# A change to a kernel

A Trainium2 kernel in raw Bass. Each change is traced through the code before it is run; then its result is given, and at the end why.

## The inputs

From the reference program:

~~~python
D_MODEL = 1024
BATCH = 1
SEQ = 512
DEPTH = 2
CHUNK = 64
Q_BLOCK = 128
EPS = 1e-6
MLA_HEADS = 6
MLA_Q_RANK = 256
MLA_KV_RANK = 128
MLA_NOPE = 64
MLA_ROPE = 32
MLA_V = 64
ROPE_THETA = 10000.0
DIFF_HEADS = 6
DIFF_QK = 32
DIFF_V = 2 * DIFF_QK
CH_HEADS = 4
CH_HD = 64
CH_LEFT = 8
CH_BAND = (CH_LEFT + 1) * CHUNK
REL_MAX = 256
N_REL = REL_MAX + CHUNK
MLA_WIDTH = MLA_HEADS * MLA_V
DIFF_WIDTH = DIFF_HEADS * DIFF_V
CH_WIDTH = CH_HEADS * CH_HD
MIX_WIDTH = MLA_WIDTH + DIFF_WIDTH + CH_WIDTH
IN_MLA = MLA_Q_RANK + MLA_KV_RANK + MLA_ROPE
IN_DIFF = 2 * DIFF_HEADS * 2 * DIFF_QK + DIFF_HEADS * DIFF_V
IN_CH = 3 * CH_WIDTH
IN_WIDTH = IN_MLA + IN_DIFF + IN_CH
D_FF = 2816
CONV_W = 3
HEAD_DIM = 64
ROT_DIM = HEAD_DIM // 4
ROPE_THETA_2 = 500000.0
A_Q_HEADS = 8
A_KV_HEADS = 2
A_WINDOW = 128
B_GROUPS = ((128, 1), (512, 4), (2048, 16))
N_B_GROUPS = 3
B_HEADS_PER_GROUP = 4
D_FF_2 = 4 * D_MODEL
PLE_DIM = 256
N_BRANCHES = 2
LN_EPS = 1e-5
B_W = B_HEADS * HEAD_DIM
def setup_inputs(seed=0):
    out = dict(first_inputs(seed))
    for name, value in second_inputs(seed + 1).items():
        if name != "x":
            out[name + "_2"] = value
    return out
def setup_inputs(seed=0):
    import zlib
    import numpy as np
    out = dict(_drawn_inputs(seed))
    spreads = {}
    factors = {'attn_norm': 3.848,
     'mla_q_norm': 8.0,
     'mla_kv_norm': 5.795,
     'diff_norm': 24.944,
     'mla_out_norm': 23.451,
     'chunk_out_norm': 26.044,
     'ffn_norm': 7.211,
     'ffn_conv_b': 6.729,
     'final_norm': 82.061,
     'b_gate_2': 114.825,
     'a_sink_2': 200.0,
     'b_ple_gate_2': 5.865}
    for name, (base, spread) in spreads.items():
        noise = np.random.default_rng([zlib.crc32(name.encode()), seed]).standard_normal(out[name].shape)
        drawn = base * np.exp(spread * noise) if base else spread * noise
        out[name] = __import__('jax').numpy.asarray(drawn.astype(out[name].dtype))
    for name, factor in factors.items():
        out[name] = (out[name] * factor).astype(out[name].dtype)
    return out
~~~

## The kernel

This version passes the check below. Parts that the changes do not touch are left out, as marked.

~~~python
import math
from contextlib import ExitStack
import numpy as np
import concourse.bass as bass
from concourse import mybir
F32 = mybir.dt.float32
F32R = mybir.dt.float32r
I32 = mybir.dt.int32
U8 = mybir.dt.uint8
ALU = mybir.AluOpType
ACT = mybir.ActivationFunctionType
AX = mybir.AxisListType
P = 128
S = 512
NTB = S // P
D = 1024
NC_ = D // P
# ... lines 18 to 20 left out
UNIT = 1024
RING = 4
# ... lines 23 to 25 left out
CH_H, CH_HD, CHUNK, REL_MAX = 4, 64, 64, 256
FF1, FF1_C = 2816, 22
FF1_GROUPS = (8, 8, 6)
A_QH, A_KVH, HD = 8, 2, 64
B_G, B_HG = 3, 4
B_RES = (1, 4, 4)
# ... lines 32 to 47 left out
        _at += _w
N_ALL = _at
# ... lines 50 to 57 stand in the diff
ITEM_AT = {24: "Q0", 25: "K0", 26: "Q1", 27: "V0", 28: "V1", 29: "Q2", 30: "Q3", 31: "K1", 32: "Q4", 33: "Q5", 34: "K2",
           35: "V2", 36: "V3"}
# ... lines 60 to 64 left out
BANK = []
# ... lines 66 to 68 left out
USE = [BANK[:_i].count(BANK[_i]) for _i in range(len(BANK))]
# ... lines 70 to 73 left out
        self.sink = self.on = self.chunks = self.root = self.mean = self.back = self.sd = self.var = self.sums = self.aux = self.quarter = self.pair = 0
# ... lines 75 to 77 left out
    at = [k * its // (4 * n_tiles) for k in range(4 * n_tiles)]
# ... lines 79 to 81 left out
        self.maps, self.n, self.kind, self.scale, self.vs = maps, n, kind, scale, vs
        self.base, self.oc, self.qb, self.first, self.last = base, oc, qb, first, last
        self.more = more
def build(nc, xt, weights, cols, k1, k2, relb, pos_row, pos_col, pt, out):
    ctx = ExitStack()
    with ctx:
        sem = lambda n: ctx.enter_context(nc.semaphore(n))
# ... lines 89 to 104 left out
        raw = [place(f"w_raw{i}", [P, UNIT], F32, take(4096)) for i in range(RING)]
        whi = [place(f"w_hi{i}", [P, UNIT], F32R, take(4096)) for i in range(RING)]
        wlo = [place(f"w_lo{i}", [P, UNIT], F32R, take(4096)) for i in range(RING)]
        sq = [place(f"sq{i}", [P, S], F32, take(KB2)) for i in range(4)]
        rx = place("rx", [P, S], F32, take(KB2))
        tmp = [place(f"tmp{i}", [P, S], F32, take(KB2)) for i in range(3)]
        col_at = take(4 * N_COLS)
        col = place("col", [P, N_COLS], F32, col_at)
        small = place("small", [P, 320], F32, take(4 * 320))
# ... lines 114 to 116 left out
        bias = place("bias", [P, CH_H, S], F32, tab_at)
# ... lines 118 to 120 left out
        kc2 = place("kc2", [P, N_K2 + N_ALL - N_COLS], F32, tab_at)
# ... lines 122 to 126 left out
        own = start + size - own_at
# ... lines 128 to 162 left out
        aq = [c_(f"aq{i}", [P, S]) for i in range(4)]
        bq = [c_(f"bq{i}", [P, S]) for i in range(6)]
        bk = [c_(f"bk{i}", [P, S]) for i in range(6)]
        O2 = carve(own_at, own_at + own)
        ak = [O2(f"ak{i}", [P, S]) for i in range(2)]
        rowt = O2("rowt", [P, S])
# ... lines 169 to 173 left out
        ohi = O2m("ohi", [P, 6, S], F32R)
        olo = O2m("olo", [P, 6, S], F32R)
# ... lines 176 to 178 left out
        O2p = carve(own_at, own_at + own)
        praw = O2p("praw", [P, 2, S])
# ... lines 181 to 187 stand in the diff
        ngm = lambda s: small[:, 16 + s % 16:17 + s % 16]
        rsum = lambda s: small[:, 32 + s % 16:33 + s % 16]
        rinv2 = lambda s: small[:, 48 + s % 16:49 + s % 16]
        rinv = lambda k: rinvs[:, k:k + 1]
        esk = lambda s: small[:, 64 + s % 16:65 + s % 16]
# ... lines 193 to 200 stand in the diff
        fac = small[:, 240:272]
        rstx = small[:, 288:292]
# ... lines 203 to 209 stand in the diff
            c = COL[name, layer] + j
            if c < N_COLS:
# ... lines 212 to 219 left out
        d_free = [sem(f"d_free{i}") for i in range(4)]
# ... lines 221 to 227 left out
        val_ready = sem("val_ready")
        hi_ready = sem("hi_ready")
        lo_ready = sem("lo_ready")
        sq_ready = sem("sq_ready")
        sq_used = sem("sq_used")
# ... lines 233 to 255 left out
        kcopy = sem("kcopy")
        s_done = sem("s_done")
        s_free = sem("s_free")
        ngm_ready = sem("ngm_ready")
        exp_done = sem("exp_done")
        p_ready = sem("p_ready")
# ... lines 262 to 275 stand in the diff
            own_square = sq[(NC_ + (2 * NC_ + 3) * l + 3) % 4][:, :].rearrange("p (q c) -> p q c", q=NTB)
            own_query = dq[0][:, :].rearrange("p (q c) -> p q c", q=NTB)
            return ([own_square, vd[:, :, 0:P], vd[:, :, P:2 * P]], [vd[:, :, 2 * P:3 * P], vm[:, :, 0:P], vm[:, :, P:2 * P]],
                    [own_query, vc[:, :, 0:P]])
        def tasks_1(b, l):
            d, c_, m_ = [], [], []
# ... lines 282 to 304 left out
            for h in range(MLA_H):
                for qb in range(NTB):
                    n = P * (qb + 1)
                    after = [tile_1(l, f"K{h // 2}"), tile_1(l, f"Q{h}")] if qb == 0 else []
                    more = dict(kcopy=6 * l + 1 + h) if qb == 0 else {}
                    m_.append(Task([(mq[b][h][:, qb * P:(qb + 1) * P], mk[b][h][:, 0:n])], n, "norm", MLA_QK ** -0.5,
                                   [vm[:, kb, h * 64:h * 64 + 64] for kb in range(qb + 1)],
                                   0, None, qb, False, False, add=kc1[:, S - n:S], after=after,
# ... lines 313 to 318 stand in the diff
                for qb in range(NTB):
                    k0, k1_ = max(qb - 1, 0), min(qb + 2, NTB)
                    n = P * (k1_ - k0)
                    off = P if qb == 0 else 0
# ... lines 323 to 329 stand in the diff
                    for qb in range(NTB):
                        k0, k1_ = (max(qb - 1, 0), min(qb + 2, NTB)) if g == 0 else (qb, qb + 1)
                        n = P * (k1_ - k0)
                        off = P if g == 0 and qb == 0 else 0
                        at = K2[f"w{g}"] + off
                        r = slice(64 * (h % 2), 64 * (h % 2) + 64)
                        c = 2 * g + h // 2
# ... lines 337 to 344 stand in the diff
        TASKS.update({("2", l): tasks_2(l) for l in range(L)})
        for kind in ("diff", "norm"):
            for e, t in enumerate(t for l in range(L) for t in TASKS["1", l] if t.kind == kind):
                t.more["e"] = e + 1
        SLOT_TASK, counts = {}, (0, 0, 0)
        for ts in TASKS.values():
            for t in ts:
# ... lines 352 to 358 stand in the diff
            return lambda i: (mk[b][2:6] + mq[b][2:4], mq[b][4:6]) if i < EARLY else (pr[a], pT[a])
        def slots_2(i):
            return pr2, pT2
        QUARTERS = {it: 2 for it in range(24)}
        QUARTERS.update({12: 0, 13: 4, 14: 4, 15: 0})
# ... lines 364 to 372 stand in the diff
            def first_unit(s):
                sp.dma_start(raw[s][:, :], weights[s]).then_inc(w_loaded[s], 16)
# ... lines 375 to 417 left out
        def _(pe):
# ... lines 419 to 543 left out
            def quarters(n, src):
                for _ in range(n):
                    tile_part(q.unit % 4, BANK[q.tile], src, q.quarter % 4)
                    q.quarter += 1
# ... lines 548 to 559 left out
            def attention_1(ts, slots, fill):
                n = len(ts)
                on0 = q.on
                for it in range(-1, n + 3):
# ... lines 564 to 569 left out
                        for tile_n in t.more.get("after", ()):
# ... lines 571 to 591 left out
                    if 0 <= it - 3 < n:
# ... lines 593 to 599 left out
                        last.then_inc(pv_done, 1)
                q.on += n
            def turn_chunk(l, src, c):
# ... lines 603 to 605 left out
                else:
                    pe.wait_ge(lo_ready, q.chunk + c - 3)
                q.chunks += 1
                pe.wait_ge(on_scaled, q.chunks)
# ... lines 610 to 660 stand in the diff
            pe.wait_ge(par_in, 48)
            keep_busy(3, kc1[:, 0:S])
            for l in range(L):
                a, b = in_buf[l], 1 - in_buf[l]
                A, B = (hi[a], lo[a]), (hi[b], lo[b])
# ... lines 666 to 746 left out
            def factor_from_row():
# ... lines 748 to 757 left out
                keep_busy(2, kc2[:, K2["cos"]:K2["cos"] + S])
# ... lines 759 to 768 stand in the diff
            def layer_norm(x_sem, x_count):
# ... lines 770 to 773 left out
                nc.tensor.matmul(ps[:, 6, :], avg, x[:, NC_ - 1, :], start=False, stop=True).then_inc(mean_ready, 1)
# ... lines 775 to 781 stand in the diff
                need = q.chunk
                q.chunk += NC_
                dense(5, A, NC_, need)
                values(4, 2, 384, A, need, natural)
                values(4, 2, 512, A, need, by4)
# ... lines 787 to 811 stand in the diff
                    tile(q.unit % 4, BANK[q.tile], 0, P, P, M, range(4), None, q.unit + 1, USE[q.tile]).then_inc(part_done, 1)
                    q.tile += 1
                    tile(q.unit % 4, BANK[q.tile], 4 * P, P, P, M, (4, 5), None, q.unit + 1, USE[q.tile]).then_inc(w_used, 1)
# ... lines 815 to 839 left out
        def _(dve):
# ... lines 841 to 843 left out
            def link(ins):
                step[0] += 1
                ins.then_inc(dve_step, 1)
                dve.wait_ge(dve_step, step[0])
# ... lines 848 to 858 left out
            def low(src, dst, i):
                dve.wait_ge(hi_ready, q.chunk + 1)
                V.tensor_tensor(dst[1][:, i, :], src, dst[0][:, i, :].bitcast(F32), ALU.subtract).then_inc(lo_ready, 1)
                q.chunk += 1
# ... lines 863 to 918 left out
            def attention_1(ts, slots, lam, side):
                n = len(ts)
                on0 = q.on
                for it in range(n + 4):
# ... lines 923 to 948 left out
                    if own:
                        i, t = it - 4, ts[it - 4]
                        dve.wait_ge(pv_done, t.id + 1)
                        dve.wait_ge(rinv_ready, on0 + i + 1)
                        link(V.tensor_scalar(t.more["out"], ps[:, TO_BANK[i % 3], 0:64], rinv(t.more["ss"]), None, ALU.mult))
                    if 1 <= it <= n:
                        t = ts[it - 1]
                        V.reciprocal(rinv(t.more["ss"]), rsum(t.s0)).then_inc(rinv_ready, 1)
                    if own:
                        if ts[i].more["e"] > 1:
                            dve.wait_ge(on_ready, ts[i].more["e"] - 1)
                        V.tensor_tensor_reduce(out=ps[:, TO_BANK[i % 3], 64:128], in0=ps[:, TO_BANK[i % 3], 0:64], in1=ts[i].more["out"], scale=1.0,
                                               scalar=0.0, op0=ALU.mult, op1=ALU.add,
# ... lines 962 to 1000 stand in the diff
            swap16 = list(range(16, 32)) + list(range(16))
            swap8 = list(range(8, 16)) + list(range(8)) + list(range(16, 32))
            def distances():
# ... lines 1004 to 1008 left out
                for qb in range(NTB):
                    off, n = P * (qb * (qb + 1) // 2), P * (qb + 1)
                    V.tensor_scalar(dist[:, off:off + n], posf[:, 0:n], pci[:, qb:qb + 1], None, ALU.subtract).then_inc(tab_ready, 1)
# ... lines 1012 to 1057 left out
            for l in range(L):
                a, b = in_buf[l], 1 - in_buf[l]
                A, B = (hi[a], lo[a]), (hi[b], lo[b])
# ... lines 1061 to 1241 left out
            A, B = (hi[0], lo[0]), (hi[1], lo[1])
# ... lines 1243 to 1271 left out
            for l in range(L):
                def rope_tile(dst, r):
# ... lines 1274 to 1278 left out
                    V.tensor_tensor(tmp[2][:, :], ps[:, bank, :], cos2, ALU.mult).then_inc(free(), 1)
# ... lines 1280 to 1288 left out
                def dilated(it):
# ... lines 1290 to 1326 stand in the diff
                    for k in range(2):
                        dve.wait_ge(gate_ready, 2 * NC_ * l + 2 * c + k + 1)
# ... lines 1329 to 1331 left out
                    for k in (2, 1):
                        dve.wait_ge(d_free[BANK[q.tile - k]], USE[q.tile - k] + 1)
                    V.tensor_tensor(o[:, :], o[:, :], tmp[2][:, :], ALU.add).then_inc(val_ready, 1)
# ... lines 1335 to 1375 left out
        def _(act):
# ... lines 1377 to 1383 left out
            def high(src, dst, i, **kw):
                A_(dst[0][:, i, :], src, ACT.Identity if kw else ACT.Copy, **kw).then_inc(hi_ready, 1)
# ... lines 1386 to 1432 left out
            def attention_1(ts, slots, side):
                n = len(ts)
                on0 = q.on
                for it in range(n + 3):
# ... lines 1437 to 1444 left out
                    if 0 <= it - 2 < n:
                        i, t = it - 2, ts[it - 2]
                        act.wait_ge(t_done, t.id + 1)
                        if t.id >= 2:
                            act.wait_ge(pv_done, t.id - 1)
                        A_(slots(i)[1][t.id % 2][:, 0:t.n], ps[:, TO_BANK[i % 3], 0:t.n], ACT.Copy).then_inc(pt_ready, 1)
                    if 0 <= it - 3 < n and ts[it - 3].kind == "diff":
                        i, t = it - 3, ts[it - 3]
                        act.wait_ge(pv_done, t.id + 1)
                        act.wait_ge(rinv_ready, on0 + i + 1)
                        o_ap, k = ps[:, TO_BANK[i % 3], 0:64], t.more["ss"]
                        A_(t.more["out"], o_ap, ACT.Copy, scale=rinv(k))
                        if t.more["e"] > 1:
                            act.wait_ge(od_ready, t.more["e"] - 1)
                        A_(ps[:, TO_BANK[i % 3], 64:128], o_ap, ACT.Square, scale=rinv(k),
# ... lines 1460 to 1501 stand in the diff
            act.dma_start(bias[:, 2:4, :], relb[0][:, 2:4, :]).then_inc(aux_in, 16)
            R = slice(64, 96)
            tabs = 0
            kr = tmp[1]
            for l in range(L):
                a, b = in_buf[l], 1 - in_buf[l]
                A, B = (hi[a], lo[a]), (hi[b], lo[b])
# ... lines 1509 to 1533 left out
                def side(it):
                    if l == 0 and it == 3:
                        act.wait_ge(tab_ready, tabs + 1)
                        A_(sin1[R, :], sin1[R, :], ACT.Sin).then_inc(tab_act, 1)
                        A_(cos1[R, :], cos1[R, :], ACT.Sin).then_inc(tab_act, 1)
                    elif it == FULL_END[FULL.index("cc2")] + 2:
                        for i in range(3):
                            act.wait_ge(*landed(f"cc{i}"))
                            square(cc[i][:, :])
                    elif it == AT_STATS + 1:
                        act.wait_ge(*landed("stats"))
                        root(2)
                    elif it == AT_SPREAD + 2:
                        q.bcd += 1
                        act.wait_ge(bc_used, q.bcd)
                        high(mval[0][:, :], (mhi, mlo), 0)
                        for i in (1, 2):
                            act.wait_ge(*landed(f"sp{i - 1}"))
                            high(mval[i][:, :], (mhi, mlo), i)
                        q.norm += 1
                    elif it - 1 in ITEM_AT:
                        name = ITEM_AT[it - 1]
                        kind, j, bank = name[0], int(name[1]), bank_of(name)
                        if name == "V3":
                            act.wait_ge(w_used, q.unit + len(FULL) + 3)
                        else:
                            q.part += 1
                        if kind in "KV" and name != "V3":
                            act.wait_ge(part_done, q.part)
                        if kind == "K":
                            A_(mk[b][2 * j][0:64, :], ps[0:64, bank, :], ACT.Copy)
                            A_(mk[b][2 * j + 1][0:64, :], ps[64:128, bank, :], ACT.Copy).then_inc(freed(name), 1)
                        elif kind == "V":
                            A_(vm[:, j, :], ps[:, bank, 0:384], ACT.Copy).then_inc(freed(name), 1)
                    elif it == AT_FACTOR:
                        q.var += 1
                        act.wait_ge(var_ready, q.var)
                        A_(fac[:, 0:28], fac[:, 0:28], ACT.Sqrt).then_inc(sd_ready, 1)
                    if it in (AT_KR + 2, 28):
                        if it == AT_KR + 2:
                            act.wait_ge(rope_done, l + 1)
                        for h in ((0, 1), (2, 3, 4, 5))[it == 28]:
                            A_(mk[b][h][64:128, :], kr[64:128, :], ACT.Copy).then_inc(kcopy, 1)
# ... lines 1577 to 1627 left out
            A, B = (hi[0], lo[0]), (hi[1], lo[1])
# ... lines 1629 to 1642 left out
            for l in range(L):
# ... lines 1644 to 1647 left out
                A_(ak[1][64:128, :], ak[0][0:64, :], ACT.Copy).then_inc(kcopy, 1)
# ... lines 1649 to 1652 left out
                def gate(j):
                    tile_ready()
                    A_(gate_s[j][:, :], ps[:, BANK[q.tile], :], ACT.Identity,
                       bias=pcol("b_gate", l, 8 * (j % 2) + j // 2)).then_inc(free(), 1)
                def gates(it):
                    for j in range(N_GATE):
# ... lines 1659 to 1685 stand in the diff
                    for k in range(2):
# ... lines 1687 to 1723 left out
        at = 0
# ... lines 1725 to 1810 left out
def constants():
# ... lines 1812 to 1825 left out
    k2 = np.zeros((P, N_K2), np.float32)
# ... lines 1827 to 1829 left out
    c1 = np.arange(P)[None]
# ... lines 1831 to 1834 left out
    cos, sin = np.cos(ang.astype(np.float64)).T, np.sin(ang.astype(np.float64)).T
    k2[:, K2["cos"]:K2["cos"] + S] = 1
# ... lines 1837 to 1849 stand in the diff
    from concourse.bass_utils import run_bass_kernel_spmd
    a = {k: np.asarray(v) for k, v in inputs.items()}
    k1, k2 = constants()
# ... lines 1853 to 1871 left out
~~~

## The check

Each version is built for the chip and then run in the instruction-level simulator with its race detector on. The run must end, and the outputs must be finite and agree with the reference within bounds. A version can fail by a data race, a semaphore race, a deadlock, NaN or inf, wrong values, a read of memory that it has not written, or a refusal by the build. The simulator fills memory that was never written with NaN and refuses most reads of bytes that still belong to an earlier tile.

## Change 1, to the kernel above

~~~diff
--- before.py
+++ after.py
@@ -50,8 +50,8 @@
 N_COLS = COL["b_gate", 0]
 K1 = dict(mask=0, ident=512, halves=640, ones=642, inv=643, sign=644, qs=645)
 N_K1 = 648
-K2 = dict(wa=0, w0=384, w1=768, w2=896, cos=1024, sin=1536, sel=2048, avg=2304, eps=2432)
-N_K2 = 2434
+K2 = dict(wa=0, w0=384, w1=768, w2=896, cos=1024, sin=1536, own=2048, avg=2560, eps=2561)
+N_K2 = 2563
 ORDER_1 = ["cq0", "ck0", "cc0", "cc1", "cc2", "dq1", "stats", "dk1", "kr", "sp0", "sp1", "dq2", "dk2", "cq1", "ck1",
            "Q0", "K0", "Q1", "V0", "V1", "Q2", "Q3", "K1", "Q4", "Q5", "K2", "V2", "V3"]
 FULL = ["cq0", "ck0", "cc0", "cc1", "cc2", "dq1", "dk1", "kr", "dq2", "dk2", "cq1", "ck1"]
@@ -181,7 +181,8 @@
         phi = O2p("phi", [P, 2, S], F32R)
         plo = O2p("plo", [P, 2, S], F32R)
         ps = ctx.enter_context(nc.psum_tensor("ps", [P, 8, 512], F32))
-        S_BANK, T_BANK, O_BANK, TO_BANK, C_BANK = (4, 5, 6), (7, 0), 1, (7, 0, 1), (4, 5, 6, 7)
+        S_BANK, TO_BANK, C_BANK = (4, 5, 6), (7, 0, 1), (4, 5, 6, 7)
+        MD_BANK, W_BANK, OT_BANK = 4, 5, (6, 7, 0, 1, 4, 6)
         cv = [ps[:, 4 + i, :] for i in range(2)]
         fv = [ps[:, 6 + i, :] for i in range(2)]
         acc = ps[:, 7, :]
@@ -193,8 +194,8 @@
         var = small[:, 80:112].rearrange("p (t w) -> p t w", w=8)
         sdv = small[:, 112:144].rearrange("p (t w) -> p t w", w=8)
         rst = small[:, 144:176].rearrange("p (t w) -> p t w", w=8)
-        mb = small[:, 176:224].rearrange("p (g t h) -> p g t h", g=3, t=4)
-        db = small[:, 224:272].rearrange("p (g t h) -> p g t h", g=3, t=4)
+        md_all = small[:, 176:272]
+        md = md_all.rearrange("p (t s g h) -> p t s g h", t=4, s=2, g=3)
         lamt = small[:, 272:288]
         quot = lambda s: small[:, s % 16:s % 16 + 1]
         ss = small[:, 176:240]
@@ -203,7 +204,8 @@
         ident = kc1[:, K1["ident"]:K1["ident"] + P]
         ones = kc1[:, K1["ones"]:K1["ones"] + 1]
         halves = kc1[:, K1["halves"]:K1["halves"] + 2]
-        avg = kc2[:, K2["avg"]:K2["avg"] + P]
+        one_avg = kc2[:, K2["avg"]:K2["avg"] + 1]
+        avg = one_avg.to_broadcast([P, P])
         eps_of = lambda k: kc2[0:1, K2["eps"] + k:K2["eps"] + k + 1]
         root_row = tmp[2][0:1, :]
         def pcol(name, layer, j):
@@ -262,14 +264,14 @@
         t_done = sem("t_done")
         pt_ready = sem("pt_ready")
         pv_done = sem("pv_done")
-        o_free = sem("o_free")
-        row_done = sem("row_done")
-        row_ready = sem("row_ready")
+        o2_ready = sem("o2_ready")
+        ri_ready = sem("ri_ready")
+        md_turned = sem("md_turned")
+        ob_scaled = sem("ob_scaled")
+        o_turned = sem("o_turned")
         gate_ready = sem("gate_ready")
         wexp_in = sem("wexp_in")
         wexp = sem("wexp")
-        wrow = sem("wrow")
-        wbc = sem("wbc")
         o_done = sem("o_done")
         relu_done = sem("relu_done")
         def natural_out(l):
@@ -313,6 +315,9 @@
                                    out=mn[h // 2][:, qb, 64 * (h % 2):64 * (h % 2) + 64],
                                    ss=24 + 6 * qb + h, value=tile_1(l, f"V{qb}") if h == 0 else None, **more))
             return d[0:8] + c_[0:8] + d[8:24] + m_ + c_[8:16]
+        by_block = lambda t: t[:, :].rearrange("p (q c) -> p q c", q=NTB)
+        ao = [by_block(t) for t in [rowt] + aq[0:3]]
+        bo = [by_block(t) for t in [aq[3]] + bq[0:5]]
         def tasks_2(l):
             ts = []
             for h in range(A_QH):
@@ -323,7 +328,7 @@
                     kv, r = h // (A_QH // A_KVH), slice(64 * (h % 2), 64 * (h % 2) + 64)
                     ts.append(Task([(aq[h // 2][r, qb * P:(qb + 1) * P], ak[0 if kv == h % 2 else 1][r, k0 * P:k1_ * P])],
                                    n, "sink", HD ** -0.5, [v2[:, kb, kv * 64:kv * 64 + 64] for kb in range(k0, k1_)],
-                                   64 * (h % 2), aq[h // 2], qb, h % 2 == 0 and qb == 0, h % 2 == 1 and qb == NTB - 1,
+                                   0, None, qb, False, False, out=ao[h // 2][:, qb, 64 * (h % 2):64 * (h % 2) + 64], at=len(ts) + 1,
                                    add=kc2[:, K2["wa"] + off:K2["wa"] + off + n], sink=pcol("sink", l, h)))
             for g in range(B_G):
                 for h in range(B_HG):
@@ -337,8 +342,8 @@
                         vo = 128 + 256 * g + 64 * h
                         ts.append(Task([(bq[c][r, qb * P:(qb + 1) * P], bk[c][r, k0 * P:k1_ * P])], n, "raw", HD ** -0.5,
                                        [v2[:, kb, vo:vo + 64] for kb in range(k0, k1_)],
-                                       64 * (h % 2), bq[c], qb, h % 2 == 0 and qb == 0, h % 2 == 1 and qb == NTB - 1,
-                                       add=kc2[:, at:at + n], m=mb[:, g, qb, h:h + 1], d=db[:, g, qb, h:h + 1], g=g,
+                                       0, None, qb, False, False, out=bo[c][:, qb, 64 * (h % 2):64 * (h % 2) + 64],
+                                       add=kc2[:, at:at + n], m=md[:, qb, 0, g, h:h + 1], d=md[:, qb, 1, g, h:h + 1], g=g,
                                        rope=L + 17 * l + 5 + 2 * (c + 1)))
             return ts
         TASKS = {("1", l): tasks_1(1 - l % 2, l) for l in range(L)}
@@ -352,7 +357,7 @@
                 t.id, t.s0, t.p0 = counts
                 for m in range(len(t.maps)):
                     SLOT_TASK[t.s0 + m] = t.id
-                counts = (t.id + 1, t.s0 + len(t.maps), t.p0 + (t.kind in ("diff", "sink")))
+                counts = (t.id + 1, t.s0 + len(t.maps), t.p0 + (t.kind == "diff"))
         in_buf = {l: l % 2 for l in range(L)}
         def slots_1(l):
             a, b = in_buf[l], 1 - in_buf[l]
@@ -364,9 +369,18 @@
         FULL_END = [1, 3, 5, 7, 9, 11, 13, 14, 17, 19, 21, 23]
         AT_STATS, AT_SPREAD, AT_KR = 12, 15, 20
         AT_FACTOR, AT_SCALE = 60, 62
-        N_ROPE, N_GATE, N_CHAIN, N_COMBINE = 12, 10, 4, 2
+        N_ROPE, N_GATE, N_CHAIN, N_COMBINE = 12, 12, 2, 2
         FILL, FILL_END = pieces(N_ROPE + N_GATE, len(TASKS["2", 0]))
-        WBANK = (4, 5, 6, 7, 0, 1)
+        nat = ps[:, MD_BANK, 0:64].rearrange("p (t s x) -> p t s x", t=4, s=2)
+        res = ps[:, MD_BANK, 64:96].rearrange("p (t s h) -> p t s h", t=4, s=2)
+        wm = ps[:, W_BANK, 0:192].rearrange("p (o t s x) -> p o t s x", o=2, t=4, s=2)
+        ws = ps[:, W_BANK, 0:192].rearrange("p (a s g h) -> p a s g h", a=8, s=2, g=3)
+        low_m = small[:, 0:32].rearrange("p (a h) -> p a h", a=8)
+        sum_w = small[:, 32:64].rearrange("p (a h) -> p a h", a=8)
+        e_all = small[:, 80:176]
+        e_w = e_all.rearrange("p (a g h) -> p a g h", a=8, g=3)
+        z_w = ps[:, W_BANK, 320:352].rearrange("p (a h) -> p a h", a=8)
+        w_w = ps[:, W_BANK, 384:480].rearrange("p (a g h) -> p a g h", a=8, g=3)
         block = ctx.enter_context(nc.Block())
         @block.sync
         def _(sp):
@@ -610,51 +624,37 @@
                 for tb in range(NTB):
                     last = nc.tensor.transpose(ps[:, C_BANK[c % 4], tb * P:(tb + 1) * P], src[:, tb, :], ident)
                 last.then_inc(chunk_turned, 1)
-            def attention(ts, slots, fill):
+            def attention(l, ts, slots, fill):
                 n = len(ts)
                 for it in range(-1, n + 3):
                     if it + 1 < n:
                         t = ts[it + 1]
                         if t.more.get("rope"):
                             pe.wait_ge(rope_done, t.more["rope"])
-                        if t.more.get("kcopy"):
-                            pe.wait_ge(kcopy, t.more["kcopy"])
-                        for tile_n in t.more.get("after", ()):
-                            pe.wait_ge(d_free[BANK[tile_n]], USE[tile_n] + 1)
-                        for lq, rk in t.maps:
-                            if q.s >= 3:
-                                pe.wait_ge(s_free, q.s - 2)
-                            nc.tensor.matmul(ps[:, S_BANK[q.s % 3], 0:t.n], lq, rk, start=True, stop=True).then_inc(s_done, 1)
-                            q.s += 1
+                        if q.s >= 3:
+                            pe.wait_ge(s_free, q.s - 2)
+                        lq, rk = t.maps[0]
+                        nc.tensor.matmul(ps[:, S_BANK[q.s % 3], 0:t.n], lq, rk, start=True, stop=True).then_inc(s_done, 1)
+                        q.s += 1
                     if it >= 0:
                         fill(it)
                     if 0 <= it - 2 < n:
-                        t = ts[it - 2]
-                        if t.kind == "raw":
-                            pe.wait_ge(exp_done, t.s0 + len(t.maps))
-                        else:
-                            pe.wait_ge(p_ready, t.p0 + 1)
-                        if q.task >= 2:
-                            pe.wait_ge(pt_ready, q.task - 1)
+                        i, t = it - 2, ts[it - 2]
+                        pe.wait_ge(exp_done, t.s0 + 1)
+                        if i >= 3:
+                            pe.wait_ge(o2_ready, n * l + i - 2)
                         for kb in range(t.n // P):
-                            last = nc.tensor.transpose(ps[:, T_BANK[q.task % 2], kb * P:(kb + 1) * P],
-                                                       slots(it - 2)[0][t.s0 % 6][:, kb * P:(kb + 1) * P], ident)
+                            last = nc.tensor.transpose(ps[:, TO_BANK[i % 3], kb * P:(kb + 1) * P],
+                                                       slots(i)[0][t.s0 % 6][:, kb * P:(kb + 1) * P], ident)
                         last.then_inc(t_done, 1)
                         q.task += 1
                     if 0 <= it - 3 < n:
-                        t = ts[it - 3]
+                        i, t = it - 3, ts[it - 3]
                         pe.wait_ge(pt_ready, t.id + 1)
-                        if t.first and q.o:
-                            pe.wait_ge(o_free, q.o)
-                        if t.more.get("value"):
-                            pe.wait_ge(d_free[BANK[t.more["value"]]], USE[t.more["value"]] + 1)
                         for kb, v in enumerate(t.vs):
-                            last = nc.tensor.matmul(ps[t.base:t.base + 64, O_BANK, t.qb * P:(t.qb + 1) * P], v,
-                                                    slots(it - 3)[1][t.id % 2][:, kb * P:(kb + 1) * P],
+                            last = nc.tensor.matmul(ps[:, TO_BANK[i % 3], 0:64], slots(i)[1][t.id % 2][:, kb * P:(kb + 1) * P], v,
                                                     start=(kb == 0), stop=(kb == len(t.vs) - 1))
                         last.then_inc(pv_done, 1)
-                        if t.last:
-                            q.o += 1
             def keep_busy(n, rows):
                 for _ in range(n):
                     nc.tensor.matmul(ps[:, 2, :], ident, rows, start=True, stop=True)
@@ -759,10 +759,10 @@
             pe.wait_ge(r_ready, q.bca)
             pe.wait_ge(aux_in, 32 + 16 * L)
             pe.wait_ge(sq_used, q.sq + NC_ - 1)
-            nc.tensor.matmul(ps[0:1, 4, :], avg[:, 0:1], rx[:, :], start=True, stop=False)
+            nc.tensor.matmul(ps[0:1, 4, :], one_avg, rx[:, :], start=True, stop=False)
             q.sq += NC_
             pe.wait_ge(sq_ready, q.sq)
-            nc.tensor.matmul(ps[0:1, 4, :], avg[:, 0:1], sq[(q.sq - 1) % 4][:, :], start=False, stop=True).then_inc(sq_used, 1)
+            nc.tensor.matmul(ps[0:1, 4, :], one_avg, sq[(q.sq - 1) % 4][:, :], start=False, stop=True).then_inc(sq_used, 1)
             factor_from_row()
             A, B = (hi[0], lo[0]), (hi[1], lo[1])
             M = (ohi, olo)
@@ -775,7 +775,7 @@
                 for c in range(NC_):
                     q.sq += 1
                     pe.wait_ge(sq_ready, q.sq)
-                    nc.tensor.matmul(ps[0:1, 4, :], avg[:, 0:1], sq[(q.sq - 1) % 4][:, :], start=(c == 0),
+                    nc.tensor.matmul(ps[0:1, 4, :], one_avg, sq[(q.sq - 1) % 4][:, :], start=(c == 0),
                                      stop=(c == NC_ - 1)).then_inc(sq_used, 1)
                 factor_from_row()
             for l in range(L):
@@ -787,25 +787,38 @@
                 all_read()
                 pe.wait_ge(rope_done, L + 17 * l + 5)
                 pe.wait_ge(kcopy, L * 6 + 2 * (l + 1))
-                attention(TASKS["2", l], slots_2, lambda it: quarters(FILL[it], A) if it < len(FILL) else None)
-                pe.wait_ge(o_free, q.o)
-                for k, src in enumerate((mb, db)):
+                attention(l, TASKS["2", l], slots_2, lambda it: quarters(FILL[it], A) if it < len(FILL) else None)
+                pe.wait_ge(s_free, q.s)
+                pe.wait_ge(exp_done, q.s)
+                for tb in range(NTB):
+                    k = slice(32 * tb, 32 * tb + 32)
+                    for r in range(4):
+                        nc.tensor.matmul(nat[:, tb, :, :].rearrange("p s (g h) -> p s g h", g=2),
+                                         kc2[k, K2["own"] + r * P:K2["own"] + (r + 1) * P], md[k, r, :, 1:3, :],
+                                         start=(r == 0), stop=(r == 3))
+                for r in range(4):
+                    for tb in range(NTB):
+                        last = nc.tensor.matmul(res[32 * tb:32 * tb + 32, r, :, :], ident[:, r:P:4], md[:, tb, :, 0, :],
+                                                start=True, stop=True)
+                last.then_inc(md_turned, 1)
+                pe.wait_ge(o2_ready, len(TASKS["2", l]) * (l + 1))
+                for c in range(4):
+                    for tb in range(NTB):
+                        last = nc.tensor.transpose(ps[:, OT_BANK[c], tb * P:(tb + 1) * P], ao[c][:, tb, :], ident)
+                    last.then_inc(o_turned, 1)
+                oneed = q.chunk
+                quarters(4 * N_CHAIN, A)
+                for pair in range(2):
+                    bank = ps[:, OT_BANK[4 + pair], :]
+                    if pair:
+                        pe.wait_ge(lo_ready, oneed + 1)
                     for g in range(B_G):
-                        bank = WBANK[3 * k + g]
+                        pe.wait_ge(ob_scaled, 6 * l + 3 * pair + g + 1)
                         for tb in range(NTB):
-                            last = nc.tensor.matmul(ps[0:4, bank, tb * P:(tb + 1) * P], src[:, g, tb, :], ident,
-                                                    start=True, stop=True)
-                        last.then_inc(row_done, 1)
-                quarters(4 * N_CHAIN, A)
-                pe.wait_ge(wrow, 3 * (l + 1))
-                pe.wait_ge(row_ready, 6 * (l + 1))
-                for pair in range(2):
-                    for g in range(B_G):
-                        bank = WBANK[3 * pair + g]
-                        nc.tensor.matmul(ps[:, bank, :], kc2[0:4, K2["sel"] + pair * P:K2["sel"] + (pair + 1) * P],
-                                         bk[g][0:4, :], start=True, stop=True).then_inc(wbc, 1)
+                            last = nc.tensor.matmul(bank[:, tb * P:(tb + 1) * P] if g == 0 else bank[:, tb:S:4],
+                                                    bo[2 * g + pair][:, tb, :], ident, start=(g == 0), stop=(g == B_G - 1))
+                    last.then_inc(o_turned, 1)
                 quarters(4 * N_COMBINE, A)
-                oneed = q.chunk
                 q.chunk += 6
                 pe.wait_ge(lo_ready, oneed + 6)
                 for c in range(NC_):
@@ -962,39 +975,37 @@
                                                accum_out=ss[:, ts[i].more["ss"]:ts[i].more["ss"] + 1]).then_inc(on_ready, 1)
                     side(it)
                 q.on += n
-            def attention(ts, slots, lam=None, side=None):
+            def attention(l, ts, slots, side):
                 n = len(ts)
-                for it in range(n + 3):
+                for it in range(n + 4):
                     if it < n:
-                        t, pb = ts[it], slots(it)[0]
-                        for m in range(len(t.maps)):
-                            s = q.s
-                            dve.wait_ge(s_done, s + 1)
-                            if s - 6 in SLOT_TASK:
-                                dve.wait_ge(t_done, SLOT_TASK[s - 6] + 1)
-                            p_ap = pb[s % 6][:, 0:t.n]
-                            s_ap = ps[:, S_BANK[s % 3], 0:t.n]
-                            m_ap = t.more.get("m", ngm(s))
-                            V.tensor_tensor_reduce(out=p_ap, in0=s_ap, in1=t.more["add"], scale=-t.scale, scalar=3.0e38,
-                                                   op0=ALU.add, op1=ALU.min, accum_out=m_ap).then_inc(s_free, 1)
-                            if t.kind == "sink":
-                                dve.wait_ge(s_free, s + 1)
-                                q.sink += 1
-                                V.scalar_tensor_tensor(out=m_ap, in0=t.more["sink"], scalar=-1.0, in1=m_ap,
-                                                       op0=ALU.mult, op1=ALU.min).then_inc(ngm_ready, 1)
-                            q.s += 1
-                    if 1 <= it <= n:
-                        t, pb = ts[it - 1], slots(it - 1)[0]
-                        s = t.s0
-                        if t.kind != "raw":
-                            dve.wait_ge(exp_done, s + len(t.maps))
-                        p0 = pb[s % 6][:, 0:t.n]
+                        t, s = ts[it], ts[it].s0
+                        dve.wait_ge(s_done, s + 1)
+                        if s - 6 in SLOT_TASK:
+                            dve.wait_ge(t_done, SLOT_TASK[s - 6] + 1)
+                        m_ap = t.more.get("m", ngm(s))
+                        V.tensor_tensor_reduce(out=slots(it)[0][s % 6][:, 0:t.n], in0=ps[:, S_BANK[s % 3], 0:t.n], in1=t.more["add"],
+                                               scale=-t.scale, scalar=3.0e38, op0=ALU.add, op1=ALU.min,
+                                               accum_out=m_ap).then_inc(s_free, 1)
                         if t.kind == "sink":
-                            link(V.tensor_tensor(rsum(s), rsum(s), esk(s), ALU.add))
-                            link(V.reciprocal(rinv2(s), rsum(s)))
-                            V.tensor_scalar(p0, p0, rinv2(s), None, ALU.mult).then_inc(p_ready, 1)
-                    if side:
-                        side(it)
+                            dve.wait_ge(s_free, s + 1)
+                            V.tensor_scalar(m_ap, t.more["sink"], -1.0, m_ap, ALU.mult, ALU.min).then_inc(ngm_ready, 1)
+                    if 1 <= it <= n and ts[it - 1].kind == "sink":
+                        t, s = ts[it - 1], ts[it - 1].s0
+                        dve.wait_ge(exp_done, s + 1)
+                        link(V.tensor_scalar(rsum(s), rsum(s), esk(s), None, ALU.add))
+                        V.reciprocal(rinv2(s), rsum(s)).then_inc(ri_ready, 1)
+                    if 0 <= it - 4 < n:
+                        i, t = it - 4, ts[it - 4]
+                        dve.wait_ge(pv_done, t.id + 1)
+                        o_ap = ps[:, TO_BANK[i % 3], 0:64]
+                        if t.kind == "sink":
+                            dve.wait_ge(ri_ready, 4 * A_QH * l + t.more["at"])
+                            V.tensor_scalar(t.more["out"], o_ap, rinv2(t.s0), None, ALU.mult).then_inc(o2_ready, 1)
+                        else:
+                            V.tensor_copy(t.more["out"], o_ap).then_inc(o2_ready, 1)
+                    side(it)
+                q.s += n
             dve.wait_ge(par_in, 48)
             prep(lambda c: pcol("attn_norm", 0, c), (hi[0], lo[0]))
             R = slice(64, 96)
@@ -1290,37 +1301,34 @@
                     for j in range(N_ROPE):
                         if FILL_END[j] + 1 == it:
                             rope_tile((bq, bk)[j % 2][j // 2], B_RES[j // 4])
-                attention(TASKS["2", l], slots_2, side=dilated)
+                attention(l, TASKS["2", l], slots_2, dilated)
                 q.tile += N_GATE + N_CHAIN + N_COMBINE
                 q.unit += N_GATE + N_CHAIN + N_COMBINE
-                for c in range(4):
-                    low(aq[c][:, :], (ohi, olo), c)
-                m_, d_ = bk[0:3], bk[3:6]
-                H4 = slice(0, 4)
-                dve.wait_ge(row_ready, 6 * (l + 1))
-                link(V.tensor_tensor(rowt[H4, :], m_[0][H4, :], m_[1][H4, :], ALU.min))
-                link(V.tensor_tensor(rowt[H4, :], rowt[H4, :], m_[2][H4, :], ALU.min))
-                for g in range(B_G):
-                    V.tensor_tensor(m_[g][H4, :], m_[g][H4, :], rowt[H4, :], ALU.subtract).then_inc(wexp_in, 1)
-                for g in range(B_G):
-                    dve.wait_ge(wexp, 3 * l + g + 1)
-                    link(V.tensor_tensor(d_[g][H4, :], d_[g][H4, :], m_[g][H4, :], ALU.mult))
-                link(V.tensor_tensor(d_[0][H4, :], d_[0][H4, :], d_[1][H4, :], ALU.add))
-                link(V.tensor_tensor(d_[0][H4, :], d_[0][H4, :], d_[2][H4, :], ALU.add))
-                link(V.reciprocal(rowt[H4, :], d_[0][H4, :]))
-                for g in range(B_G):
-                    V.tensor_tensor(m_[g][H4, :], m_[g][H4, :], rowt[H4, :], ALU.mult).then_inc(wrow, 1)
+                ob = lambda c: ps[:, OT_BANK[c], :]
+                dve.wait_ge(md_turned, l + 1)
+                for o in range(2):
+                    last = V.tensor_copy(ps[:, W_BANK, 96 * o:96 * o + 96], md_all)
+                link(last)
+                V.tensor_copy(wm[:, 0, :, :, 4:12], nat)
+                link(V.tensor_copy(wm[:, 1, :, :, 0:4], res))
+                by_g = lambda t: t.rearrange("p a g h -> p a h g")
+                link(V.tensor_reduce(low_m, by_g(ws[:, :, 0, :, :]), axis=AX.X, op=ALU.min))
+                V.tensor_tensor(by_g(e_w), by_g(ws[:, :, 0, :, :]), low_m.to_broadcast([P, 8, 4, 3]),
+                                ALU.subtract).then_inc(wexp_in, 1)
+                low(ob(0), (ohi, olo), 0)
+                dve.wait_ge(wexp, l + 1)
+                link(V.tensor_tensor(ws[:, :, 0, :, :], e_w, ws[:, :, 1, :, :], ALU.mult))
+                link(V.reduce_sum(sum_w, by_g(ws[:, :, 0, :, :]), axis=AX.X))
+                link(V.reciprocal(z_w, sum_w))
+                link(V.tensor_tensor(by_g(w_w), by_g(e_w), z_w.to_broadcast([P, 8, 4, 3]), ALU.mult))
                 for pair in range(2):
                     for g in range(B_G):
-                        dve.wait_ge(wbc, 6 * l + 3 * pair + g + 1)
-                        bank = WBANK[3 * pair + g]
-                        u_ = bq[2 * g + pair]
-                        link(V.tensor_tensor(u_[:, :], u_[:, :], ps[:, bank, :], ALU.mult))
-                    link(V.tensor_tensor(bq[pair][:, :], bq[pair][:, :], bq[2 + pair][:, :], ALU.add))
-                    V.tensor_tensor(tmp[pair][:, :], bq[pair][:, :], bq[4 + pair][:, :], ALU.add).then_inc(val_ready, 1)
-                for pair in range(2):
-                    low(tmp[pair][:, :], (ohi, olo), 4 + pair)
-                q.val += 2
+                        a = 0 if g == 0 else 4
+                        o4 = bo[2 * g + pair].rearrange("p q (h d) -> p q h d", h=2)
+                        f = w_w[:, a:a + 4, g, 2 * pair:2 * pair + 2]
+                        V.tensor_tensor(o4, o4, f.to_broadcast([P, NTB, 2, 64]), ALU.mult).then_inc(ob_scaled, 1)
+                for c in range(1, 6):
+                    low(ob(c), (ohi, olo), c)
                 for c in range(NC_):
                     dve.wait_ge(lo_ready, q.chunk - 1)
                     o = tmp[q.val % 2]
@@ -1460,42 +1468,27 @@
                            accum_out=ss[:, k:k + 1]).then_inc(od_ready, 1)
                     side(it)
                 q.on += n
-            def attention(ts, slots, side=None):
+            def attention(ts, slots, side):
                 n = len(ts)
                 for it in range(n + 3):
                     if it < n:
-                        t, pb = ts[it], slots(it)[0]
-                        for m in range(len(t.maps)):
-                            s = q.s
-                            act.wait_ge(s_free, s + 1)
-                            if t.kind == "sink":
-                                q.sink += 1
-                                act.wait_ge(ngm_ready, q.sink)
-                                A_(esk(s), t.more["sink"], ACT.Exp, bias=ngm(s))
-                            p_ap = pb[s % 6][:, 0:t.n]
-                            A_(p_ap, p_ap, ACT.Exp, bias=t.more.get("m", ngm(s)), scale=-1.0,
-                               accum_out=t.more.get("d", rsum(s))).then_inc(exp_done, 1)
-                            q.s += 1
+                        t, s = ts[it], ts[it].s0
+                        act.wait_ge(s_free, s + 1)
+                        if t.kind == "sink":
+                            q.sink += 1
+                            act.wait_ge(ngm_ready, q.sink)
+                            A_(esk(s), t.more["sink"], ACT.Exp, bias=ngm(s))
+                        p_ap = slots(it)[0][s % 6][:, 0:t.n]
+                        A_(p_ap, p_ap, ACT.Exp, bias=t.more.get("m", ngm(s)), scale=-1.0,
+                           accum_out=t.more.get("d", rsum(s))).then_inc(exp_done, 1)
+                        q.s += 1
                     if 0 <= it - 2 < n:
-                        t = ts[it - 2]
+                        i, t = it - 2, ts[it - 2]
                         act.wait_ge(t_done, t.id + 1)
                         if t.id >= 2:
                             act.wait_ge(pv_done, t.id - 1)
-                        A_(slots(it - 2)[1][t.id % 2][:, 0:t.n], ps[:, T_BANK[t.id % 2], 0:t.n], ACT.Copy).then_inc(pt_ready, 1)
-                    if 0 <= it - 3 < n and ts[it - 3].last:
-                        t = ts[it - 3]
-                        act.wait_ge(pv_done, t.id + 1)
-                        src = ps[:, O_BANK, :]
-                        g = t.more.get("g", 0)
-                        if g:
-                            r = B_RES[g]
-                            A_(t.oc[:, :].rearrange("p (i r) -> p r i", r=r), src.rearrange("p (r i) -> p r i", r=r),
-                               ACT.Copy).then_inc(o_free, 1)
-                        else:
-                            A_(t.oc[:, :], src, ACT.Copy).then_inc(o_free, 1)
-                        q.o += 1
-                    if side:
-                        side(it)
+                        A_(slots(i)[1][t.id % 2][:, 0:t.n], ps[:, TO_BANK[i % 3], 0:t.n], ACT.Copy).then_inc(pt_ready, 1)
+                    side(it)
             act.wait_ge(par_in, 48)
             prep(lambda c: pcol("attn_norm", 0, c), (hi[0], lo[0]), ready=False)
             act.dma_start(bias[:, 0:2, :], relb[0][:, 0:2, :]).then_inc(aux_in, 16)
@@ -1659,27 +1652,20 @@
                         if FILL_END[N_ROPE + j] + 1 == it:
                             gate(j)
                 attention(TASKS["2", l], slots_2, gates)
-                for k in range(2):
-                    for g in range(B_G):
-                        act.wait_ge(row_done, 6 * l + 3 * k + g + 1)
-                        dst, src = bk[3 * k + g][0:4, :], ps[0:4, WBANK[3 * k + g], :]
-                        r = B_RES[g]
-                        if g:
-                            dst, src = dst.rearrange("p (i r) -> p r i", r=r), src.rearrange("p (r i) -> p r i", r=r)
-                        A_(dst, src, ACT.Copy).then_inc(row_ready, 1)
-                act.wait_ge(o_free, q.o)
-                for c in range(4):
-                    high(aq[c][:, :], (ohi, olo), c)
-                for g in range(B_G):
-                    act.wait_ge(wexp_in, 3 * l + g + 1)
-                    A_(bk[g][0:4, :], bk[g][0:4, :], ACT.Exp, scale=-1.0).then_inc(wexp, 1)
+                def turned_high(c):
+                    act.wait_ge(o_turned, 6 * l + c + 1)
+                    high(ps[:, OT_BANK[c], :], (ohi, olo), c)
+                turned_high(0)
+                act.wait_ge(wexp_in, l + 1)
+                A_(e_all, e_all, ACT.Exp, scale=-1.0).then_inc(wexp, 1)
+                for c in range(1, 4):
+                    turned_high(c)
                 for j in range(N_GATE, N_GATE + N_CHAIN):
                     gate(j)
-                for pair in range(2):
-                    q.val += 1
-                    act.wait_ge(val_ready, q.val)
-                    high(tmp[pair][:, :], (ohi, olo), 4 + pair)
-                    gate(N_GATE + N_CHAIN + pair)
+                for c in range(4, 6):
+                    turned_high(c)
+                for j in range(N_GATE + N_CHAIN, 2 * NC_):
+                    gate(j)
                 for b in (2, 3):
                     act.wait_ge(d_free[b], q.freed(b))
                 for c in range(NC_):
@@ -1837,13 +1823,11 @@
     for b in (0, 64):
         k2[b:b + 16, K2["cos"]:K2["cos"] + S] = np.concatenate([cos, cos])
         k2[b:b + 16, K2["sin"]:K2["sin"] + S] = np.concatenate([sin, -sin])
-    k2[:, K2["avg"]:K2["avg"] + P] = 1.0 / D
+    k2[:, K2["avg"]] = 1.0 / D
     k2[:, K2["eps"]] = EPS
     k2[:, K2["eps"] + 1] = LN_EPS
-    for pair in range(2):
-        for h in range(2):
-            at = K2["sel"] + pair * P + h * 64
-            k2[2 * pair + h, at:at + 64] = 1
+    for r in range(B_RES[1]):
+        k2[:, K2["own"] + r * P:K2["own"] + (r + 1) * P] = (c1 // 4 == p % 32) & (c1 % 4 == r)
     return k1, k2
 def kernel(**inputs):
     import concourse.bacc as bacc
~~~

### Trace

**Step 1. Hunks in order.**
- K2: `sel` (256 columns) becomes `own` (512) and `avg` shrinks to one column; N_K2 goes from 2434 to 2563, so kc2 grows 516 bytes per partition.
- Banks: T_BANK, O_BANK and WBANK go; MD_BANK 4, W_BANK 5 and OT_BANK (6,7,0,1,4,6) arrive.
- `small`: mb and db become md over columns 176:272.
- `avg` becomes a zero-step broadcast; `one_avg` is one column.
- Semaphores: o_free, row_done, row_ready, wrow and wbc go; o2_ready, ri_ready, md_turned, ob_scaled and o_turned arrive.
- Outputs move to ao = rowt, aq0..2 and bo = aq3, bq0..4, tokens on partitions.
- p0 counts only diff tasks. N_GATE, N_CHAIN, N_COMBINE become 12, 2, 2 (still 16). Views nat, res, wm, ws, e_w, z_w, w_w are added.
- PE, DVE and ACT attention for layer kind 2 are rewritten, and so is the combine on all three.
- constants(): `own` selector is filled, `sel` dropped.

**Step 2. PE attention and the three TO banks.** Task i transposes into `TO_BANK[i % 3]`, ACT copies it out (pt_ready), the PV matmul writes columns 0:64 of the same bank, and DVE drains it at it-4. For i=3 PE waits `o2_ready >= n*l + 1`, the drain of task 0. For a middle task, i=20, it waits n*l+18, the drain of task 17, which used bank 20 % 3 = 2. That is the right task. PV waits pt_ready, so ACT's read of the bank is over. At the tail DVE runs n+4 trips and drains task n-1 at it=n+3. No cycle appears: the drain of task i-3 falls in DVE's trip i+1, which needs score i+1, and PE issues score i+3 before that transpose.

**Step 3. Are outputs written over live queries?** Head pair c writes ao[c] = aq[c-1], and aq0 was last read by task 7 (h=1, qb=3). Task 8's drain follows its pv_done, after task 7's scores on PE's in-order matmuls. bo[1] = bq0 is likewise written by c=1 tasks after c=0 tasks. aq3 (bo[0]) is last read by heads 6 and 7. For rowt, the lines that place neighbours (169 to 173) are left out; it is a tile of the same carve as ak.

**Step 4. Sink arithmetic.** m_ap = min(-sink, m), with m_ap a pointer scalar; s_free is waited for before it is read. rsum + esk is linked and the reciprocal increments ri_ready, which the drain awaits at `4*A_QH*l + at`; at runs 1..32 and there are 32 sink tasks per layer. `rinv2(t.s0)` is used three trips later out of 16 slots. This closes.

**Step 5. Turning md.** PE waits `s_free >= q.s` and `exp_done >= q.s`, so every m and d has landed and bank 4's scores are read. For nat, block tb: the selector has `c1 // 4 == p % 32` and `c1 % 4 == r`, so column c takes partition 32tb + c//4 of residue block r, token 4(32tb + c//4) + r = 128tb + c. Correct. Each tb finishes r=0..3 before the next tb starts, so a start that clears bits harms no open group. For res, each matmul is a complete group into quadrant tb. Its index is also right: token 128tb + 4j + r lands on partition 32tb + j.

One hazard: nat's operands start at partitions 0, 32, 64, 96, so consecutive matmuls are different row tiles writing bank 4. The Trainium skill's PSUM page says different row tiles may not access one bank at once and software must keep them apart; nothing separates tb=0's last from tb=1's first. This is a chip hazard within one engine queue; whether the simulator's detector reports it is not shown.

**Step 6. DVE weights.** The two md copies and the nat and res copies precede the min, with links on the last of each pair. wm's x = 12 is (g,h); nat fills groups 1 and 2 at 4:12 in natural order, res fills group 0 at 0:4 in residue order. Each tensor_tensor takes at most one PSUM tensor: e_w and low_m are SBUF, z_w and w_w PSUM. Columns: ws 0:192, z_w 320:352, w_w 384:480, disjoint. low_m and sum_w reuse ngm and rsum columns after exp_done. ACT's Exp on e_all waits wexp_in, and DVE waits wexp `l + 1`. The order of dimensions that `to_broadcast` adds is the builder's affair and is not printed.

**Step 7. Bank reuse in the turn.** Banks 6,7,0,1 take ao[0..3] after all o2_ready and s_free. Pair 0 then writes bank 4: DVE's nat and res reads came before its ob_scaled. Pair 1 writes bank 6: PE waits `lo_ready >= oneed + 1`, meaning ohi and olo chunk 0 are both taken from it. ACT's high(0) precedes low(0) by hi_ready. These close.

**Step 8. Waits of the combine.** ob_scaled counts 6 per layer and PE waits 6l + 3pair + g + 1, in DVE's order. o_turned counts 4 + 2 = 6; ACT waits 6l + c + 1. ACT runs gates 12 and 13 between turned_high(3) and turned_high(4), matching PE's `quarters(4 * N_CHAIN, A)` before pair 0. PE waits on DVE's low(0), DVE on ACT's high(0) and Exp, and neither waits on a later PE item. No deadlock.

**Step 9. Does the accumulation over g hold together?** The lines are:
`bank[:, tb * P:(tb + 1) * P] if g == 0 else bank[:, tb:S:4]` with `start=(g == 0)`.
All four tb of g=0 are issued first, each with start, into one 2 KiB bank on all four quadrants. The skill's PSUM page states that a first_mm matmul clears the written bits of the whole bank on the quadrants it writes, then sets its own columns.

By hand:
- g=0, tb=0: bits set on columns 0..127.
- tb=1, start: all cleared, then 128..255 set.
- tb=2: only 256..383 set.
- tb=3: only 384..511 set. Data of the other columns remains, bits clear.
- g=1, tb=0, no start, columns 0,4,...,508: below 384 the bit is clear, so the matmul overwrites; from 384 on it adds.
- g=1, tb=1..3: the same for columns 1, 2, 3 modulo 4.
- g=2: all bits set, so it adds.

Result: columns 0..383 hold groups 1 and 2 only; group 0's weighted part is lost for tokens 0..383. Columns 384..511 hold all three.

Could something make it harmless? No zero fill precedes it, and the start of tb=1..3 is unconditional at g=0. Unlike nat in step 5, these groups are still open when the next start arrives. Both pairs in both layers suffer the same.

**Step 10. Remaining places.** The lost term is one of three shares of a softmax-like weighting, finite and of ordinary size, feeding ohi and olo chunks 4 and 5 and so the output projection. `one_avg` and `avg` read the column that constants() fills. The kc2 space total cannot be formed, since lines 118 to 126 are partly left out.

**Step 11. Weighing.** On the chip the loss in step 9 is certain on every schedule, raises no error, and leaves finite values. The row-tile neighbours in step 5 are the lesser risk, since their effect depends on overlap and on what the detector checks. Builder refusals, such as over broadcast operands, are not supported by a printed line. The forecast is that the run ends and the outputs disagree with the reference.

Verdict before the run: it gives wrong values (chance of passing: 10 in 100).

### Result

The version failed with a data race.

~~~text
PsumBankConflict: PSUM bank conflict (core 0): PE WRITE(ps) and the earlier PE WRITE(ps) both use PSUM bank 4, partitions 0-31, and nothing orders them: the earlier instruction is PE instruction #6967 and engine PE is only synchronized with PE instructions through #6961. PSUM collision: two Tensor Engine matmuls from different row tiles (stationary operands at SBUF partitions 0 and 32, tiling mode 32x128) write the same PSUM bank quadrant (partitions 0-127 and 0-127) without ordering. The PE array runs different row tiles of one tiling mode concurrently; on trn2 this is NRT error 1004 (PSUM_COLLISION) at 4 or more fp32 columns per matmul and silently wrong sums at 1-2 columns.
Prior Instruction I-7775 :  PE Matmult out=[dt.float32@ps_set+2048:[[4096, 128], [1, 16]]] in=[dt.float32@small_75_set+252:[[320, 32], [12, 2], [1, 8]], dt.float32@kc2_81_set+2432:[[2691, 32], [1, 128]]] start_tensor_calc=False stop_tensor_calc=True tile_size=(32, 128) tile_position=(0, 0) 
Current Instruction I-7776 :  PE Matmult out=[dt.float32@ps_set+2064:[[4096, 128], [1, 16]]] in=[dt.float32@small_75_set+10420:[[320, 32], [12, 2], [1, 8]], dt.float32@kc2_81_set+88160:[[2691, 32], [1, 128]]] start_tensor_calc=True stop_tensor_calc=False tile_size=(32, 128) tile_position=(32, 0) 
~~~

## Trying a fix

Step 5 found this: the `nat` matmuls I-7775 (SBUF partition 0) and I-7776 (partition 32) write bank 4 unordered. PE must await each `tb`'s completion; `md_turned` can count that. Step 9's repeated `start` in the `g == 0` turn needs its own cure.

~~~diff
--- before.py
+++ after.py
@@ -794,7 +794,9 @@
                     k = slice(32 * tb, 32 * tb + 32)
                     for r in range(4):
-                        nc.tensor.matmul(nat[:, tb, :, :].rearrange("p s (g h) -> p s g h", g=2),
-                                         kc2[k, K2["own"] + r * P:K2["own"] + (r + 1) * P], md[k, r, :, 1:3, :],
-                                         start=(r == 0), stop=(r == 3))
+                        last = nc.tensor.matmul(nat[:, tb, :, :].rearrange("p s (g h) -> p s g h", g=2),
+                                                kc2[k, K2["own"] + r * P:K2["own"] + (r + 1) * P], md[k, r, :, 1:3, :],
+                                                start=(r == 0), stop=(r == 3))
+                    last.then_inc(md_turned, 1)
+                    pe.wait_ge(md_turned, 5 * l + tb + 1)
                 for r in range(4):
                     for tb in range(NTB):
@@ -817,5 +819,5 @@
                         for tb in range(NTB):
                             last = nc.tensor.matmul(bank[:, tb * P:(tb + 1) * P] if g == 0 else bank[:, tb:S:4],
-                                                    bo[2 * g + pair][:, tb, :], ident, start=(g == 0), stop=(g == B_G - 1))
+                                             bo[2 * g + pair][:, tb, :], ident, start=(g == 0 and tb == 0), stop=(g == B_G - 1))
                     last.then_inc(o_turned, 1)
                 quarters(4 * N_COMBINE, A)
@@ -1306,5 +1308,5 @@
                 q.unit += N_GATE + N_CHAIN + N_COMBINE
                 ob = lambda c: ps[:, OT_BANK[c], :]
-                dve.wait_ge(md_turned, l + 1)
+                dve.wait_ge(md_turned, 5 * (l + 1))
                 for o in range(2):
                     last = V.tensor_copy(ps[:, W_BANK, 96 * o:96 * o + 96], md_all)
~~~

Each row tile now completes before the next writes bank 4. `md_turned` rises four times for `nat` and once for `res`, so DVE's wait for `5 * (l + 1)` still follows both. With one `start` per turned bank, later `g == 0` blocks overwrite clear bits and `g` 1 and 2 add. PE waits only on its own earlier matmuls, so no cycle arises. The remaining risk is a fault in left-out lines, such as tile overlap, or in the broadcast dimensions. Chance of passing: 77 in 100.

The patched version stopped with an error in the simulator.

~~~text
RuntimeError: I-7889: start=False matmul into ps outside an open accumulation group in that PSUM bank (none started, already stopped, or the data belongs to another group): missing start=True?
~~~

### A second try, on top of the first

The first fault no longer shows: its error is gone. The new message prints no bank or line. The likely place is the turn rewritten by the first try: `tb` 0 with `start` opens only columns 0 to 127, yet `tb` 1 to 3 write 128 to 511 with `start=False`, over earlier groups' data. That first patch fell short there. Its `stop` is also raised four times at `g == 2`, so `tb` 0 may close the bank before `tb` 1 adds. The group needs one start and one stop. Strided `g` 1 and 2 cross every `g == 0` block, so no block can be a closed group. A product with a zero column, broadcast over `S`, opens and closes the whole bank without changing the sum.

~~~diff
--- before.py
+++ after.py
@@ -51,6 +51,6 @@
 K1 = dict(mask=0, ident=512, halves=640, ones=642, inv=643, sign=644, qs=645)
 N_K1 = 648
-K2 = dict(wa=0, w0=384, w1=768, w2=896, cos=1024, sin=1536, own=2048, avg=2560, eps=2561)
-N_K2 = 2563
+K2 = dict(wa=0, w0=384, w1=768, w2=896, cos=1024, sin=1536, own=2048, avg=2560, eps=2561, zero=2563)
+N_K2 = 2564
 ORDER_1 = ["cq0", "ck0", "cc0", "cc1", "cc2", "dq1", "stats", "dk1", "kr", "sp0", "sp1", "dq2", "dk2", "cq1", "ck1",
            "Q0", "K0", "Q1", "V0", "V1", "Q2", "Q3", "K1", "Q4", "Q5", "K2", "V2", "V3"]
@@ -207,4 +207,5 @@
         one_avg = kc2[:, K2["avg"]:K2["avg"] + 1]
         avg = one_avg.to_broadcast([P, P])
+        zeros = kc2[:, K2["zero"]:K2["zero"] + 1].to_broadcast([P, S])
         eps_of = lambda k: kc2[0:1, K2["eps"] + k:K2["eps"] + k + 1]
         root_row = tmp[2][0:1, :]
@@ -817,8 +818,10 @@
                     for g in range(B_G):
                         pe.wait_ge(ob_scaled, 6 * l + 3 * pair + g + 1)
+                        if g == 0:
+                            nc.tensor.matmul(bank, ident, zeros, start=True, stop=False)
                         for tb in range(NTB):
-                            last = nc.tensor.matmul(bank[:, tb * P:(tb + 1) * P] if g == 0 else bank[:, tb:S:4],
-                                             bo[2 * g + pair][:, tb, :], ident, start=(g == 0 and tb == 0), stop=(g == B_G - 1))
-                    last.then_inc(o_turned, 1)
+                            nc.tensor.matmul(bank[:, tb * P:(tb + 1) * P] if g == 0 else bank[:, tb:S:4],
+                                             bo[2 * g + pair][:, tb, :], ident, start=False, stop=False)
+                    nc.tensor.matmul(bank, ident, zeros, start=False, stop=True).then_inc(o_turned, 1)
                 quarters(4 * N_COMBINE, A)
                 q.chunk += 6
~~~

The opener sets every column's bit after DVE has read bank 4, or after `lo_ready` for bank 6; all twelve blocks then add, and the closer covers the whole bank before `o_turned`. `constants()` fills `k2` with zeros first, so the new column is zero. The risks are four more bytes per partition in `kc2`, a zero-step moving operand, and a check that dislikes partial columns in an open group. The first two look small. Chance of passing: 72 in 100.

The patched version passed the check.

The pass places I-7889 in the pair turn, the only code the last patch altered besides the new zero column; it was not run on a chip. The two patches together cure both faults and keep the change. "`start` opens only columns 0 to 127" is false of the chip: a start clears the whole bank's bits, and the later blocks overwrite where a bit is clear. So on the chip the first try already sums rightly, and the second try answers the simulator's group check alone. Moving `stop` to the last matmul should satisfy that check and make the zero products extra; the message does not print which matmul of the turn was refused. The wait after `tb` 3 guards no later `nat` tile.

## Why change 1 failed

The Trainium skill's PSUM page decides the race: different row tiles of one tiling mode may not write one bank at once, and software must order them. Before the change the combine's turning matmuls read `src[:, g, tb, :]` and `ident` over all 128 partitions, so they were one row tile. The fault holds on the chip too: each `nat` matmul has 16 columns, and the page measures error 1004 at 4 or more.

The second fault has two halves. By the same page each `start` clears the written bits of its whole bank on the quadrants written, so an accumulation over `g` and `tb` may start only at its first matmul. In the simulator a stop ends the group, which the message's "already stopped" names as one reason: with `stop=(g == B_G - 1)`, `tb` 0 of `g` 2 closes it and `tb` 1 then writes with `start=False`. That is the likely place of I-7889. On the chip the stop flag has no measured effect, so that half is the simulator's rule.

The trace in hindsight. Step 5 found the exact pair, "nothing separates tb=0's last from tb=1's first", and the rule with it. Its sentence "Each tb finishes r=0..3 before the next tb starts" holds of issue order only, since the array runs different row tiles concurrently. The wrong step is 11, which calls it "the lesser risk, since their effect depends on overlap and on what the detector checks". The detector goes by missing order, and the PSUM bank conflict it names is what the result counts as a data race. So step 11's forecast, that the run ends with wrong values, is false. The `nat` loop also stands before the pair loop in PE's program, so it is met first.

Step 9's lost share is real by the PSUM page, but no run showed it: the race came first, and the first try removed the repeated `start`. Step 9 passed over the `stop` of the same loop, which stands on all four `tb` of `g` 2. The first try kept it. The patched version starts and stops each turned bank once.

Step 2 gives "bank 20 % 3 = 2"; that is the index, and the bank is `TO_BANK[2]` = 1. Its conclusion stands.

To carry over. When new matmuls of one tiling mode take stationary operands at different 32-partition starts and write the same quadrants of one PSUM bank, look for a semaphore wait or an explicit drain between the row tiles. An unordered pair should outrank a fault that shows only when the outputs of a finished run are compared. Where several matmuls share one accumulation group, check that it starts once, at the first, and stops once, at the last.
